# A change to a kernel

A Trainium2 kernel in raw Bass. Each change is traced through the code before it is run; then its result is given, and at the end why.

## The inputs

From the reference program:

~~~python
D_MODEL = 2048
BATCH = 1
SEQ = 256
DEPTH = 2
N_MIXERS = 2
N_ATTN_LAYERS = (DEPTH + 1) // 2
N_CONV_LAYERS = DEPTH // 2
HEAD_DIM = 128
N_HEADS = D_MODEL // HEAD_DIM
N_KV_HEADS = 4
N_REP = N_HEADS // N_KV_HEADS
IDX_HEADS = 16
IDX_DIM = 64
TOPK_MAX = 256
Q_BLOCK = 128
CONV_WIDTH = 3
FFN_HIDDEN = int(math.ceil(8 * D_MODEL / 3 / 256) * 256)
ROPE_THETA = 10000.0
RMS_EPS = 1e-6
Q_COLS = N_HEADS * HEAD_DIM
KV_COLS = N_KV_HEADS * HEAD_DIM
QI_COLS = IDX_HEADS * IDX_DIM
ATTN_IN_COLS = Q_COLS + 2 * KV_COLS + QI_COLS + IDX_DIM + IDX_HEADS
ATTN_SPLITS = (Q_COLS, Q_COLS + KV_COLS, Q_COLS + 2 * KV_COLS,
               Q_COLS + 2 * KV_COLS + QI_COLS, Q_COLS + 2 * KV_COLS + QI_COLS + IDX_DIM)
kernel_name = "hybrid_dsa_shortconv_swiglu"
_drawn_inputs = setup_inputs
def setup_inputs(seed: int = 0) -> dict:
    key = jax.random.key(seed)
    ks = jax.random.split(key, 16)
    f32 = jnp.float32
    def w(k, shape, fan_in):
        return jax.random.normal(k, shape, f32) * (fan_in ** -0.5)
    def gain(k, shape):
        return 1.0 + 0.02 * jax.random.normal(k, shape, f32)
    na, nc = N_ATTN_LAYERS, N_CONV_LAYERS
    return {
        "x": jax.random.normal(ks[0], (BATCH, SEQ, D_MODEL), f32),
        "attn_norm": gain(ks[1], (na, D_MODEL)),
        "attn_w_in": w(ks[2], (na, D_MODEL, ATTN_IN_COLS), D_MODEL),
        "attn_q_norm": gain(ks[3], (na, HEAD_DIM)),
        "attn_k_norm": gain(ks[4], (na, HEAD_DIM)),
        "attn_w_out": w(ks[5], (na, N_HEADS * HEAD_DIM, D_MODEL), N_HEADS * HEAD_DIM),
        "conv_norm": gain(ks[6], (nc, D_MODEL)),
        "conv_w_in": w(ks[7], (nc, D_MODEL, 3 * D_MODEL), D_MODEL),
        "conv_w": w(ks[8], (nc, CONV_WIDTH, D_MODEL), CONV_WIDTH),
        "conv_w_out": w(ks[9], (nc, D_MODEL, D_MODEL), D_MODEL),
        "ffn_norm": gain(ks[10], (DEPTH, D_MODEL)),
        "ffn_w_gate": w(ks[11], (DEPTH, D_MODEL, FFN_HIDDEN), D_MODEL),
        "ffn_w_up": w(ks[12], (DEPTH, D_MODEL, FFN_HIDDEN), D_MODEL),
        "ffn_w_down": w(ks[13], (DEPTH, FFN_HIDDEN, D_MODEL), FFN_HIDDEN),
    }
def setup_inputs(seed=0):
    import zlib
    import numpy as np
    out = dict(_drawn_inputs(seed))
    spreads = {}
    factors = {'attn_q_norm': 8.0, 'attn_k_norm': 8.0, 'conv_norm': 2.828, 'ffn_norm': 3.277}
    for name, (base, spread) in spreads.items():
        noise = np.random.default_rng([zlib.crc32(name.encode()), seed]).standard_normal(out[name].shape)
        drawn = base * np.exp(spread * noise) if base else spread * noise
        out[name] = jnp.asarray(drawn.astype(out[name].dtype))
    for name, factor in factors.items():
        out[name] = (out[name] * factor).astype(out[name].dtype)
    return out
~~~

## The kernel

This version passes the check below. Parts that the changes do not touch are left out, as marked.

~~~python
from contextlib import ExitStack
import numpy as np
import concourse.bass as bass
from concourse import mybir
from concourse.alu_op_type import AluOpType as ALU
ACT = mybir.ActivationFunctionType
F32 = mybir.dt.float32
F32R = mybir.dt.float32r
AX_X = mybir.AxisListType.X
P = 128
TOK = 256
D = 2048
KT = D // P
HEADS, KV, REP, HD = 16, 4, 4, 128
IH, ID = 16, 64
F = 5632
FT = F // P
TOPK = 64
EPS = 1e-6
RING = 4
SLOT = 1024
WIDE, NARROW = 512, 256
# ... lines 23 to 29 left out
S_AO = S_QKV + KV * 12
# ... lines 31 to 33 left out
S_CO = S_CV + 8 * 12
S_GU1 = S_CO + 4 * 8
S_DN1 = S_GU1 + (FT // 4) * 16
S_END = S_DN1 + 4 * 22
def trunk(nc, x, attn_w_in, attn_w_out, conv_w_in, conv_w_out, w_gate, w_up, w_down,
          gains, head_gains, conv_taps, tables, mats, bounds, out):
    with ExitStack() as ctx:
        def sb(name, shape, dt=F32, stack=ctx):
            return stack.enter_context(nc.sbuf_tensor(name, shape, dt))
        def sem(name):
            return ctx.enter_context(nc.semaphore(name))
        stage = sb("stage", [P, RING, SLOT])
        w_hi = sb("w_hi", [P, RING, SLOT], F32R)
        w_lo = sb("w_lo", [P, RING, SLOT], F32R)
        xs = sb("xs", [P, KT, 2 * TOK], F32R)
        res = sb("res", [P, KT, TOK])
# ... lines 50 to 53 left out
        cross = sb("cross", [P, 4, TOK])
        total = sb("total", [P, 4, TOK])
# ... lines 56 to 94 left out
        hs = sb("hs", [P, FT, 2 * TOK], F32R, stack=whole)
        whole.close()
        rows = [buf[:, :, :].rearrange("p (a b) t -> p a (b t)", a=2) for buf in (square, sums, gated, cross)]
# ... lines 98 to 102 left out
        ps = ctx.enter_context(nc.psum_tensor("ps", [P, 8, 512], F32))
        COS_H, SIN_H, COS_I, SIN_I = (tab[:, i, :] for i in range(4))
        ps_heads = ps[:, 4:7, :].rearrange("p b c -> p (b c)")
        IDENT, MEAN_D = (mat[:, i, :] for i in range(2))
        MEAN_H, ROT_H, ROT_I, DUP, DUP_ROT = (mat_a[:, i, :] for i in range(5))
# ... lines 108 to 111 left out
        loaded = [sem(f"loaded{i}") for i in range(RING)]
        v_loaded = [sem(f"v_loaded{i}") for i in range(RING)]
        hi_done = sem("hi_done")
        lo_done = sem("lo_done")
        slot_used = sem("slot_used")
# ... lines 117 to 120 left out
        res_added = sem("res_added")
# ... lines 122 to 185 left out
        gate_summed = sem("gate_summed")
# ... lines 187 to 189 left out
        up_summed = sem("up_summed")
        up_scaled = sem("up_scaled")
        hidden_done = sem("hidden_done")
        hidden_hi = sem("hidden_hi")
        hidden_ready = sem("hidden_ready")
        cv_cross = sem("cv_cross")
        cv_summed = sem("cv_summed")
        cv_scaled = sem("cv_scaled")
        zeros_set = sem("zeros_set")
        z_ready = sem("z_ready")
        tap_step = sem("tap_step")
        y_done = sem("y_done")
        y_hi = sem("y_hi")
# ... lines 203 to 212 stand in the diff
        def per_tile(ap, width):
            return ap.unsqueeze(2).to_broadcast([P, ap.shape[1], width])
        index_scores = prob[:, :].rearrange("p (h c) -> p h c", h=4)
        def chunk(a, h):
            return slice(P * h, P * (h + 1)) if a == 0 else slice(512 + TOK * h, 512 + TOK * (h + 1))
        def heads(ap, a):
            return (ap[:, 0:512] if a == 0 else ap[:, 512:1536]).rearrange("p (h c) -> p h c", h=4)
        def merged(*steps):
            out = {}
            for part_steps in steps:
                for at, some in part_steps.items():
                    out[at] = out.get(at, []) + some
            return out
        X_BANKS = (2, 6)
# ... lines 227 to 229 left out
        X_GAINED = (gated, total)
# ... lines 231 to 233 left out
        def _(sp):
            def load(n, pos, rows_of, width):
                k = rows_of.shape[0] // P
                if not isinstance(n, int) or n >= RING:
                    sp.wait_ge(lo_done, n - (RING - 1))
                dst = stage[:, pos, 0:k * width].rearrange("p (k n) -> p k n", k=k)
                sp.dma_start(dst, rows_of.rearrange("(k p) n -> p k n", p=P)).then_inc(loaded[pos], 16)
            def load_block(n, w, base, col, width, tiles):
                per = SLOT // width if width >= NARROW else 4
                for s in range(tiles // per):
                    load(n + s, s % RING, w[s * per * P:(s + 1) * per * P, base:][:, bass.ds(col, width)], width)
            def load_x(j):
                sp.dma_start(xin[:, :, WIDE * j:WIDE * (j + 1)],
                             x[:, WIDE * j:WIDE * (j + 1)].rearrange("(a p) n -> p a n", p=P)).then_inc(in_x[j], 16)
            sp.dma_start(mat.ap(), mats[:, 0:2, :]).then_inc(in_ident, 16)
# ... lines 249 to 251 left out
            for c in range(4):
                rows_of = w_in[c * WIDE:(c + 1) * WIDE, D + 2 * KV * HD:]
                load(S_KI + 2 * c, 2 * c % RING, rows_of[:, IH * ID:IH * ID + ID + IH], ID + IH)
                load(S_KI + 2 * c + 1, (2 * c + 1) % RING, rows_of[:, 0:NARROW], NARROW)
                if c < 2:
                    load_x(c + 2)
            with sp.Fori(1, 4) as i:
                load_block(S_QI + 4 * i, w_in, D + 2 * KV * HD, NARROW * i, NARROW, KT)
            with sp.Fori(0, KV) as g:
                n = S_QKV + 12 * g
                for s in range(4):
                    rows4 = slice(s * 4 * P, (s + 1) * 4 * P)
                    sp.wait_ge(lo_done, n + s - (RING - 1))
                    dst = stage[:, s, :].rearrange("p (k n) -> p k n", k=4)
                    for side, arrived in ((0, loaded[s]), (1, v_loaded[s])):
                        src = w_in[rows4, D + side * KV * HD:][:, bass.ds(HD * g, HD)]
                        sp.dma_start(dst[:, :, side * HD:(side + 1) * HD],
                                     src.rearrange("(k p) n -> p k n", p=P)).then_inc(arrived, 16)
                load_block(n + 4, w_in, 0, WIDE * g, NARROW, KT)
                load_block(n + 8, w_in, NARROW, WIDE * g, NARROW, KT)
            def load_wide(first, w, tiles):
                slots = tiles // 2
                with sp.Fori(0, 2) as i:
                    for u in range(2):
                        for s in range(slots):
                            load(first + 2 * slots * i + u * slots + s, (u * slots + s) % RING,
                                 w[s * 2 * P:(s + 1) * 2 * P, WIDE * u:][:, bass.ds(2 * WIDE * i, WIDE)], WIDE)
            def load_ffn(first, layer):
                with sp.Fori(0, FT // 4) as i:
                    load_block(first + 16 * i, w_gate[layer], 0, WIDE * i, WIDE, KT)
                    load_block(first + 16 * i + 8, w_up[layer], 0, WIDE * i, WIDE, KT)
            load_wide(S_AO, attn_w_out, KT)
            load_ffn(S_GU0, 0)
            load_wide(S_DN0, w_down[0], FT)
            with sp.Fori(0, 8) as i:
                for u, base in enumerate((D, 2 * D, 0)):
                    col = NARROW * i if u < 2 else (P * i) * 2
                    load_block(S_CV + 12 * i + 4 * u, conv_w_in, base, col, NARROW, KT)
# ... lines 290 to 304 stand in the diff
            def stream(n, banks, width, tiles, moving, ready=None, count=P, place=0, after=None,
                       only=None, every=1):
                per = SLOT // width if width >= NARROW else 4
                step = width if width >= NARROW else count
                for s in only or range(tiles // per):
                    pe.wait_ge(lo_done, n + every * s + 1)
                    for kk in range(per):
                        k = s * per + kk
                        if ready is not None:
                            ready(k)
                        rhs = moving(k)
                        for m in range((width + P - 1) // P):
                            at = slice(kk * step + m * P, kk * step + m * P + count)
                            bank = ps[0:count, banks[m], :]
                            slot = (place + every * s) % RING
                            full = (bank, w_hi[:, slot, at], rhs)
                            low = (bank[:, TOK:], w_lo[:, slot, at], rhs[:, 0:TOK])
                            last = k == tiles - 1
                            if last:
                                pe.matmul(*low, start=False, stop=False)
                                mm = pe.matmul(*full, start=False, stop=True)
                            else:
                                pe.matmul(*full, start=k == 0, stop=False)
                                mm = pe.matmul(*low, start=False, stop=False)
                    mm.then_inc(slot_used, 1)
                    for other in (after or {}).get(s, ()):
                        other()
            low_banks, high_banks = (0, 1, 2, 3), (4, 5, 6, 7)
            def xs_tile(k):
                return xs[:, k, :]
            def hs_tile(k):
                return hs[:, k, :]
            def xs_wait(stage_no):
                def ready(k):
                    if k % 4 == 0:
                        pe.wait_ge(xs_ready, 4 * stage_no + k // 4 + 1)
                return ready
# ... lines 342 to 345 left out
            def turn_x(j):
                pe.wait_ge(in_x[j], 16)
                if j >= 2:
                    pe.wait_ge(res_added, j - 1)
                for m in range(4):
                    for a in range(2):
                        at = TOK * (m % 2) + P * a
                        mm = pe.transpose(ps[:, X_BANKS[j % 2] + m // 2, at:at + P],
                                          xin[:, a, (4 * j + m) * P:(4 * j + m + 1) * P], IDENT)
                mm.then_inc(x_turned, 1)
            def ki_turn():
# ... lines 357 to 360 left out
                for a in range(2):
                    mm = pe.transpose(ps[:, 5, a * P:a * P + 80], kiwi[0:80, a * P:(a + 1) * P], IDENT[0:80, 0:80])
                mm.then_inc(ki_turned, 1)
            def qi_turn(i):
# ... lines 365 to 369 left out
                for m in range(2):
                    mm = pe.matmul(ps[:, 7, m * TOK:(m + 1) * TOK], ROT_I, total[:, m, :], start=True, stop=True)
                mm.then_inc(qi_turned, 1)
            def score_heads(i):
# ... lines 374 to 377 left out
                for h in range(4):
                    half = slice(ID * (h % 2), ID * (h % 2) + ID)
                    for a, (c0, c1) in enumerate(COLS):
                        mm = pe.matmul(ps[:, 4 + h, c0:c1], qir[half, h // 2, a * P:(a + 1) * P],
                                       kir[half, 0:c1 - c0], start=True, stop=True)
                mm.then_inc(score_made, 1)
            for j in range(3):
                turn_x(j)
            for c in range(4):
                stream(S_KI, (4,), ID + IH, KT, xs_tile, xs_wait(0), count=ID + IH, only=(c,), every=2)
# ... lines 388 to 390 left out
            pe.wait_ge(res_added, 4)
            stream(S_QI + 4, (2, 3), NARROW, KT, xs_tile,
                   after={0: [lambda: stat(0)], 2: [lambda: qi_turn(0)], 3: [ki_turn]})
            pe.wait_ge(qi_summed, 2)
            stream(S_QI + 8, (0, 1), NARROW, KT, xs_tile,
                   after={1: [lambda: score_heads(0)], 2: [lambda: qi_turn(1)]})
            pe.wait_ge(qi_summed, 3)
            stream(S_QI + 12, (2, 3), NARROW, KT, xs_tile,
                   after={0: [lambda: score_heads(1)], 2: [lambda: qi_turn(2)]})
            def turn_kvq(g):
# ... lines 401 to 404 left out
                for a in range(2):
                    mm = pe.transpose(ps[:, 5, a * P:(a + 1) * P], raw[:, 1, a * P:(a + 1) * P], IDENT)
                mm.then_inc(v_made, 1)
                pe.wait_ge(q_gained, 2 * g + 1)
                for m in range(2):
                    mm = pe.matmul(ps[:, 6, m * TOK:(m + 1) * TOK], ROT_H, gated[:, m, :], start=True, stop=True)
                mm.then_inc(q_turned, 1)
            def turn_q23(p):
                pe.wait_ge(q_gained, 2 * p + 2)
                for m in range(2):
                    mm = pe.matmul(ps[:, 7, m * TOK:(m + 1) * TOK], ROT_H, gated[:, 2 + m, :], start=True, stop=True)
                mm.then_inc(q_turned, 1)
            def vars_q(p):
                pe.wait_ge(q_squared, 2 * p + 2)
                pe.wait_ge(v_ready, p + 1)
                for a in range(2):
                    for h in range(REP):
                        mm = pe.matmul(ps[:, 5, 4 * a + h:4 * a + h + 1], square[:, h, a * P:(a + 1) * P],
                                       MEAN_H[:, 0:1], start=True, stop=True)
                mm.then_inc(q_var, 1)
            def logits(p):
# ... lines 426 to 428 left out
                for a, (c0, c1) in enumerate(COLS):
                    for h in range(REP):
                        mm = pe.matmul(ps_heads[:, chunk(a, h)], qr[:, h, a * P:(a + 1) * P], kr[:, 0:c1 - c0],
                                       start=True, stop=True)
                    mm.then_inc(s_made, 1)
            def turn_prob(p):
                for a, blocks in enumerate((range(4), range(4, 12))):
                    pe.wait_ge(prob_ready, 2 * p + a + 1)
                    for c in blocks:
                        mm = pe.transpose(ps_heads[:, c * P:(c + 1) * P], prob[:, c * P:(c + 1) * P], IDENT)
                    mm.then_inc(pt_made, 1)
# ... lines 440 to 473 left out
            last = KV - 1
            for j in range(4):
# ... lines 476 to 479 left out
                else:
                    pe.wait_ge(res_added, 3 + j)
                stream(S_AO + 8 * j, (low_banks, high_banks)[j % 2], WIDE, KT, hs_tile, None if j else ao_ready,
                       after=None if j else {0: [lambda: turn_q23(last), lambda: vars_q(last)],
                                             1: [lambda: logits(last)],
                                             4: [lambda: turn_prob(last), lambda: outputs(last)]})
            def project(first, q, tiles, waits, ready=None):
                slots = tiles // 2
                with pe.Fori(0, 2) as i:
                    for u in range(2):
                        waits(u)
                        pe.wait_ge(res_added, 4 * q + 2 * i + u - 1)
                        stream(first + 2 * slots * i + slots * u, (low_banks, high_banks)[u], WIDE, tiles,
                               hs_tile, ready, place=slots * u % RING)
            def ffn(layer, first, q):
                def body(i, first_time):
# ... lines 496 to 498 left out
                    else:
                        pe.wait_ge(gate_summed, fb)
                    stream(first + 16 * i, low_banks, WIDE, KT, xs_tile, xs_wait(q) if first_time else None,
                           after={6: [lambda: stat(q)]} if first_time else None)
                    if first_time:
                        pe.wait_ge(stat_root, q + 1)
                    else:
                        pe.wait_ge(up_summed, fb)
                    stream(first + 16 * i + 8, high_banks, WIDE, KT, xs_tile)
                body(0, True)
                with pe.Fori(1, FT // 4) as i:
                    body(i, False)
            def down(layer, first, q):
                blocks = (FT // 4) * (layer + 1)
                def waits(u):
                    pe.wait_ge(up_summed if u else gate_summed, blocks)
                def ready(k):
                    if k in (0, FT - 4):
                        pe.wait_ge(hidden_ready, blocks if k else blocks - 1)
                project(first, q, FT, waits, ready)
            ffn(0, S_GU0, 1)
            down(0, S_DN0, 2)
            def conv(i, first_time):
# ... lines 522 to 526 left out
                stream(n, (0, 1), NARROW, KT, xs_tile, xs_wait(2) if first_time else None)
                if not first_time:
                    pe.wait_ge(cv_summed, 3 * i - 1)
                stream(n + 4, (2, 3), NARROW, KT, xs_tile)
                if first_time:
                    stat(2)
                else:
                    pe.wait_ge(cv_summed, 3 * i)
                stream(n + 8, (4, 5), NARROW, KT, xs_tile)
            conv(0, True)
            with pe.Fori(1, 8) as i:
                conv(i, False)
            def co_waits(u):
                pe.wait_ge(cv_summed, 23 + u)
            def y_wait(k):
                if k in (0, KT - 2):
# ... lines 543 to 572 stand in the diff
                for j in range(at, at + slots):
                    n = first + per_loop * i + j
                    act.wait_ge(loaded[j % RING], 16 * ((first + j) // RING + 1) + 16 * (per_loop // RING) * i)
                    if first + j >= RING:
                        act.wait_ge(slot_used, n - (RING - 1))
                    nc.scalar.activation(w_hi[:, j % RING, :], stage[:, j % RING, :], ACT.Copy).then_inc(hi_done, 1)
            def take_cross(banks, dst, n_done, sem_out, count=P):
                act.wait_ge(slot_used, n_done)
                b0, b1 = banks
                nc.scalar.activation(dst, ps[0:count, b0:b1, TOK:], ACT.Copy).then_inc(sem_out, 1)
            def stat(no):
                act.wait_ge(stat_made, no + 1)
                act.wait_ge(const_set, 2)
                nc.scalar.activation(rms[:, :], ps[:, 7, 0:TOK], ACT.Sqrt, bias=eps[:, 0:1]).then_inc(stat_root, 1)
            def res_square(rb):
                act.wait_ge(res_added, rb + 1)
# ... lines 589 to 591 left out
                nc.scalar.activation(square[:, :, :], res[:, j4:j4 + 4, :], ACT.Square).then_inc(res_squared, 1)
            def res_high(rb):
                act.wait_ge(res_gained, rb + 1)
                j4 = 4 * (rb % 4)
                nc.scalar.activation(xs[:, j4:j4 + 4, 0:TOK], gated[:, :, :], ACT.Copy).then_inc(res_hi, 1)
            def steps_between(first, slots, steps, per_loop=0, i=0, at=0):
                for j in range(slots):
                    split(first, 1, per_loop, i, at + j)
                    for step in steps.get(j, ()):
                        step()
            act.dma_start(gain.ap(), gains).then_inc(in_gain, 16)
            def x_copy(j):
                act.wait_ge(x_turned, j + 1)
                b = X_BANKS[j % 2]
                nc.scalar.activation(res[:, 4 * j:4 * j + 4, :].rearrange("p m t -> p (m t)"),
                                     ps[:, b:b + 2, :].rearrange("p b c -> p (b c)"), ACT.Copy).then_inc(res_added, 1)
            x_copy(0)
            for j in range(4):
# ... lines 610 to 612 left out
                nc.scalar.activation(xs[:, 4 * j:4 * j + 4, 0:TOK], X_GAINED[j % 2][:, :, :],
                                     ACT.Copy).then_inc(res_hi, 1)
                for n in (2 * j, 2 * j + 1):
                    act.wait_ge(loaded[n % RING], 16 * (n // RING + 1))
                    if n >= RING:
                        act.wait_ge(slot_used, n - (RING - 1))
                    w = START_WIDTHS[n % 2]
                    nc.scalar.activation(w_hi[:, n % RING, 0:w], stage[:, n % RING, 0:w], ACT.Copy).then_inc(hi_done, 1)
# ... lines 621 to 625 left out
            def ki_halves():
                act.wait_ge(slot_used, 7)
                nc.scalar.activation(cross[0:80, 0, :], ps[0:80, 4, TOK:], ACT.Copy).then_inc(ki_cross, 1)
            def weights_of_heads():
                act.wait_ge(ki_turned, 1)
                nc.scalar.activation(wt[:, :, :], ps[:, 5, 0:TOK].rearrange("p (a c) -> p a c", a=2)[:, :, ID:ID + IH],
                                     ACT.Copy, scale=IH ** -0.5 * ID ** -0.5).then_inc(wt_ready, 1)
# ... lines 633 to 645 left out
            def gain_k(g):
# ... lines 647 to 653 left out
                nc.scalar.activation(k_gn[:, :], raw[:, 0, :], ACT.Copy, scale=hgain[:, 1:2]).then_inc(k_gained, 1)
# ... lines 655 to 668 left out
            def values(p):
                act.wait_ge(v_made, p + 1)
                nc.scalar.activation(vt[:, :, :], ps[:, 5, 0:TOK].rearrange("p (a c) -> p a c", a=2),
                                     ACT.Copy).then_inc(v_ready, 1)
# ... lines 673 to 683 left out
            def copy_pt(p):
                for a, (c0, c1) in enumerate(((0, 512), (512, 1536))):
                    act.wait_ge(pt_made, 2 * p + a + 1)
                    nc.scalar.activation(pt[:, c0:c1], ps_heads[:, c0:c1], ACT.Copy).then_inc(pt_copied, 1)
            def out_high(p):
                for a in range(2):
                    act.wait_ge(o_made, 2 * p + a + 1)
                    nc.scalar.activation(hs[:, bass.ds(4 * p, 4), a * P:(a + 1) * P],
                                         ps[:, 4 + a, :].rearrange("p (h q) -> p h q", h=4), ACT.Copy).then_inc(o_hi, 1)
# ... lines 693 to 695 left out
            def head_steps(p, at):
                steps = ([lambda: qkv_halves(p, 2)], [lambda: root_k(p), lambda: gain_q(p, 1), lambda: values(p)],
# ... lines 698 to 714 left out
            low_banks, high_banks = (0, 4), (4, 8)
            def res_steps(rb, n_done, last=False):
                def halves():
                    act.wait_ge(res_added, rb)
                    take_cross((low_banks, high_banks)[rb % 2], cross[:, :, :], n_done, res_cross)
                if last:
                    return {3: [halves]}
                if rb % 4 == 3:
                    return {3: [halves], 4: [lambda: res_high(rb), lambda: res_square(rb)]}
                return {3: [halves], 4: [lambda: res_square(rb)], 5: [lambda: res_high(rb)]}
            def project(first, q, tiles, before):
                slots = tiles // 2
                for j in range(4):
                    steps_between(first, slots, before, at=slots * j)
                    before = res_steps(4 * q + j, first + slots * (j + 1), last=q == 4)
                return before
            def hidden_tiles(fb):
                return hs[:, bass.ds(4 * fb, 4), 0:TOK]
            def gate_steps(fb, done, n_done):
                def halves():
                    if done or not isinstance(fb, int) or fb:
                        act.wait_ge(up_summed, fb + done)
                    take_cross(low_banks, cross[:, :, :], n_done, gate_cross)
                def silu():
                    act.wait_ge(gate_scaled, fb + done + 1)
                    nc.scalar.activation(gated[:, :, :], gated[:, :, :], ACT.Silu).then_inc(gate_silu, 1)
                return {11: [halves], 12: [silu]}
            def up_steps(fb, done, n_done):
                def halves():
                    act.wait_ge(gate_summed, fb + done + 1)
                    take_cross(high_banks, cross[:, :, :], n_done, up_cross)
                def high():
                    act.wait_ge(hidden_done, fb + done + 1)
                    nc.scalar.activation(hidden_tiles(fb), total[:, :, :], ACT.Copy).then_inc(hidden_hi, 1)
                return {3: [halves], 4: [high]}
            def ffn(layer, first, q, before):
                done = FT // 4 * layer
                steps_between(first, 16, before | {10: [lambda: stat(q)]} | gate_steps(0, done, first + 8))
                with act.Fori(1, FT // 4) as i:
                    steps = up_steps(i - 1, done, first + 16 * i) | gate_steps(i, done, first + 16 * i + 8)
                    steps_between(first, 16, steps, 16, i)
                return up_steps(FT // 4 - 1, done, first + 16 * (FT // 4))
            def conv_steps(i, u, n_done):
                def halves():
                    if isinstance(i, int) and i == 0 and u == 0:
                        act.wait_ge(res_added, 12)
                    else:
                        act.wait_ge(cv_summed, 3 * i + u)
                    take_cross((2 * u, 2 * u + 2), cross[:, 0:2, :], n_done, cv_cross)
                def high():
                    act.wait_ge(y_done, i + 1)
                    nc.scalar.activation(hs[:, bass.ds(2 * i, 2), 0:TOK], total[:, 0:2, :], ACT.Copy).then_inc(y_hi, 1)
                return {(7, 11, 3)[u]: [halves]} | ({4: [high]} if u == 2 else {})
            def conv(before):
                steps_between(S_CV, 12, before | conv_steps(0, 0, S_CV + 4) | {10: [lambda: stat(2)]}
                              | conv_steps(0, 1, S_CV + 8))
                with act.Fori(1, 8) as i:
                    n = S_CV + 12 * i
                    steps_between(S_CV, 12, conv_steps(i - 1, 2, n) | conv_steps(i, 0, n + 4)
                                  | conv_steps(i, 1, n + 8), 12, i)
                return conv_steps(7, 2, S_CO)
            before = project(S_AO, 1, KT, last_head_steps)
            before = ffn(0, S_GU0, 1, before)
            before = project(S_DN0, 2, FT, before)
            before = conv(before)
            before = project(S_CO, 3, KT, before)
# ... lines 781 to 798 stand in the diff
            def split(first, slots, per_loop=0, i=0, at=0):
                for j in range(at, at + slots):
                    n = first + per_loop * i + j
                    dve.wait_ge(hi_done, n + 1)
                    p = j % RING
                    tt(w_lo[:, p, :], stage[:, p, :], f32(w_hi[:, p, :]), ALU.subtract).then_inc(lo_done, 1)
            def steps_between(first, slots, steps, per_loop=0, i=0, at=0):
                for j in range(slots):
                    split(first, 1, per_loop, i, at + j)
                    for step in steps.get(j, ()):
                        step()
            def stat_sum_step(no):
                dve.wait_ge(sums_done, 4 * no + 4)
                nc.vector.tensor_reduce(colsum[:, :], sums[:, :, :].rearrange("p m t -> p t m"), AX_X,
                                        ALU.add).then_inc(stat_sum, 1)
# ... lines 814 to 816 left out
            def res_gain(rb):
                dve.wait_ge(res_added, rb + 1)
                q, j = divmod(rb, 4)
                tt(gated[:, :, :], res[:, 4 * j:4 * j + 4, :], per_tile(gain[:, q, 4 * j:4 * j + 4], TOK),
# ... lines 821 to 826 left out
            def res_sums(rb):
                dve.wait_ge(res_squared, rb + 1)
                if rb % 4:
                    dve.wait_ge(sums_done, rb)
                    tt(sums[:, :, :], sums[:, :, :], square[:, :, :], ALU.add).then_inc(sums_done, 1)
                else:
                    nc.vector.tensor_copy(sums[:, :, :], square[:, :, :]).then_inc(sums_done, 1)
            def res_steps(rb):
                q, j = divmod(rb, 4)
                bank = 4 * (rb % 2)
                def add():
                    dve.wait_ge(res_cross, rb - 3)
                    tt(total[:, :, :], ps[:, bank:bank + 4, 0:TOK], cross[:, :, :], ALU.add).then_inc(res_summed, 1)
                    dve.wait_ge(res_summed, rb - 3)
                    now = res[:, 4 * j:4 * j + 4, :]
                    tt(now, now, total[:, :, :], ALU.add).then_inc(res_added, 1)
                if q == 4:
                    return {3: [add]}
                steps = {3: [add], 4: [lambda: res_gain(rb)], 5: [lambda: res_low(rb)],
                         6: [lambda: res_sums(rb)]}
                if j == 3:
                    return {3: [add, lambda: res_gain(rb)], 4: [lambda: res_low(rb)],
                            5: [lambda: res_sums(rb), lambda: stat_sum_step(q)]}
                return steps
            def project(first, q, tiles, before):
                slots = tiles // 2
                for j in range(4):
                    steps_between(first, slots, before, at=slots * j)
                    before = res_steps(4 * q + j)
                return before
            def x_gain(j):
                dve.wait_ge(res_added, j + 1)
# ... lines 859 to 864 left out
            for j in range(4):
# ... lines 866 to 870 left out
                for n in (2 * j, 2 * j + 1):
                    dve.wait_ge(hi_done, n + 1)
                    p, w = n % RING, START_WIDTHS[n % 2]
                    tt(w_lo[:, p, 0:w], stage[:, p, 0:w], f32(w_hi[:, p, 0:w]), ALU.subtract).then_inc(lo_done, 1)
            dve.wait_ge(in_small, 80)
            def ki_sum():
                dve.wait_ge(ki_cross, 1)
                tt(kiwi[0:80, :], ps[0:80, 4, 0:TOK], cross[0:80, 0, :], ALU.add).then_inc(qi_summed, 1)
# ... lines 879 to 882 left out
            def ki_rope():
# ... lines 884 to 888 left out
                tt(kir[:, :], kir[:, :], k_sq[:, :], ALU.add).then_inc(ki_ready, 1)
                nc.vector.memset(score[:, :], 0.0).then_inc(score_step, 1)
            def qi_sum(i):
# ... lines 892 to 896 left out
                tt(two, ps[:, b0:b1, 0:TOK], cross[:, 0:2, :], ALU.add).then_inc(qi_summed, 1)
# ... lines 898 to 901 left out
            def qi_rope(i):
# ... lines 903 to 909 left out
                tt(qir[:, :, :], gated[:, 0:2, :], square[:, 0:2, :], ALU.add).then_inc(qi_ready, 1)
            def add_scores(i):
                dve.wait_ge(wt_ready, 1)
                dve.wait_ge(rel_done, i + 1)
                for h in range(4):
                    for a, (c0, c1) in enumerate(COLS):
                        dve.wait_ge(score_step, 8 * i + max(1, 2 * h + a))
                        nc.vector.scalar_tensor_tensor(score[:, c0:c1], index_scores[:, h, c0:c1],
                                                       wt[:, a, 4 * i + h:4 * i + h + 1], score[:, c0:c1],
                                                       ALU.mult, ALU.add).then_inc(score_step, 1)
# ... lines 920 to 933 left out
            def make_mask():
# ... lines 935 to 938 left out
                nc.vector.tensor_scalar(mask[:, :], mask[:, :], DROP, None, ALU.add).then_inc(top_step, 1)
                top(TOPK // 2 + 3)
                tt(mask[:, :], mask[:, :], bound[:, 1, :], ALU.min).then_inc(mask_ready, 1)
            def qkv_sum(g, u):
# ... lines 943 to 951 left out
                tt(two, ps[:, b0:b1, 0:TOK], cross[:, 0:2, :], ALU.add).then_inc(qkv_summed, 1)
                dve.wait_ge(qkv_summed, 3 * g + u + 1)
                tt(two, two, bcast(rstd[:, :], 2), ALU.mult).then_inc(qkv_scaled, 1)
            def rope_k(p):
# ... lines 956 to 960 left out
                tt(kr[:, :], kr[:, :], k_sq[:, :], ALU.add).then_inc(k_roped, 1)
# ... lines 962 to 968 left out
            def rope_q(p):
                dve.wait_ge(q_cos, p + 1)
                dve.wait_ge(q_sin, 2 * p + 2)
                tt(qr[:, :, :], qr[:, :, :], sums[:, :, :], ALU.add).then_inc(q_ready, 1)
            def logit(p):
# ... lines 974 to 977 left out
                for a, (c0, c1) in enumerate(COLS):
                    dve.wait_ge(s_made, 2 * p + a + 1)
                    for h in range(REP):
                        nc.vector.scalar_tensor_tensor(prob[:, chunk(a, h)], ps_heads[:, chunk(a, h)],
                                                       q_rt[:, a, h:h + 1], mask[:, c0:c1],
                                                       ALU.mult, ALU.add).then_inc(logit_ready, 1)
# ... lines 984 to 993 left out
            def out_low(p):
                tiles = bass.ds(4 * p, 4)
                for a in range(2):
                    dve.wait_ge(o_hi, 2 * p + a + 1)
                    tt(hs[:, tiles, TOK + a * P:TOK + (a + 1) * P], ps[:, 4 + a, :].rearrange("p (h q) -> p h q", h=4),
                       f32(hs[:, tiles, a * P:(a + 1) * P]), ALU.subtract).then_inc(o_read, 1)
            def kv_q01_steps(g):
                return {7: [lambda: qkv_sum(g, 0)], 11: [lambda: qkv_sum(g, 1)]}
            def head_steps(p, at):
                steps = ([lambda: qkv_sum(p, 2)], [lambda: rope_k(p), lambda: sin_q(p, 0)],
# ... lines 1004 to 1025 left out
            def gate_sum(fb, done):
                dve.wait_ge(gate_cross, fb + done + 1)
                tt(gated[:, :, :], ps[:, 0:4, 0:TOK], cross[:, :, :], ALU.add).then_inc(gate_summed, 1)
            def gate_scale(fb, done):
                dve.wait_ge(gate_summed, fb + done + 1)
                tt(gated[:, :, :], gated[:, :, :], bcast(rstd[:, :], 4), ALU.mult).then_inc(gate_scaled, 1)
            def up_sum(fb, done):
                dve.wait_ge(up_cross, fb + done + 1)
                tt(total[:, :, :], ps[:, 4:8, 0:TOK], cross[:, :, :], ALU.add).then_inc(up_summed, 1)
                dve.wait_ge(up_summed, fb + done + 1)
                tt(total[:, :, :], total[:, :, :], bcast(rstd[:, :], 4), ALU.mult).then_inc(up_scaled, 1)
                dve.wait_ge(up_scaled, fb + done + 1)
                dve.wait_ge(gate_silu, fb + done + 1)
                tt(total[:, :, :], total[:, :, :], gated[:, :, :], ALU.mult).then_inc(hidden_done, 1)
            def hidden_low(fb, done):
                dve.wait_ge(hidden_hi, fb + done + 1)
                tiles = bass.ds(4 * fb, 4)
                tt(hs[:, tiles, TOK:], total[:, :, :], f32(hs[:, tiles, 0:TOK]), ALU.subtract).then_inc(hidden_ready, 1)
# ... lines 1044 to 1047 left out
            def ffn(layer, first, q, before):
                done = FT // 4 * layer
# ... lines 1050 to 1053 left out
            def conv_sum(i, u):
                dst = gated if u == 0 else total
                dve.wait_ge(cv_cross, 3 * i + u + 1)
                tt(dst[:, 0:2, :], ps[:, 2 * u:2 * u + 2, 0:TOK], cross[:, 0:2, :], ALU.add).then_inc(cv_summed, 1)
# ... lines 1058 to 1061 left out
            def conv_z(i):
# ... lines 1063 to 1065 left out
                tt(z[:, :, 2:TOK + 2], gated[:, 0:2, :], total[:, 0:2, :], ALU.mult).then_inc(z_ready, 1)
            def conv_taps(i, which):
                dve.wait_ge(z_ready, i + 1)
                for t in which:
                    for m in range(2):
# ... lines 1071 to 1074 left out
                        else:
                            dve.wait_ge(tap_step, 6 * i + 2 * t + m - 1)
                            ins = nc.vector.scalar_tensor_tensor(ytap[:, m, :], src, tap, ytap[:, m, :],
                                                                 ALU.mult, ALU.add)
                        ins.then_inc(tap_step, 1)
            def conv_gate(i):
                dve.wait_ge(cv_scaled, 3 * i + 3)
                dve.wait_ge(tap_step, 6 * i + 6)
                tt(total[:, 0:2, :], total[:, 0:2, :], ytap[:, :, :], ALU.mult).then_inc(y_done, 1)
            def conv_low(i):
                dve.wait_ge(y_hi, i + 1)
                tiles = bass.ds(2 * i, 2)
                tt(hs[:, tiles, TOK:], total[:, 0:2, :], f32(hs[:, tiles, 0:TOK]), ALU.subtract).then_inc(y_ready, 1)
# ... lines 1088 to 1094 left out
                        5: [lambda: conv_low(i)]}
            def conv(before):
                steps_between(S_CV, 12, before | {7: [lambda: conv_sum(0, 0)],
                                                  10: [lambda: rstd_step(2), lambda: conv_after_stat()]} | u_steps(0))
                with dve.Fori(1, 8) as i:
                    steps_between(S_CV, 12, b_steps(i - 1) | c_steps(i) | u_steps(i), 12, i)
                return b_steps(7)
            def conv_after_stat():
                dve.wait_ge(rstd_ready, 3)
                conv_scale(0, 0)
                nc.vector.memset(z[:, :, 0:2], 0.0).then_inc(zeros_set, 1)
            before = project(S_AO, 1, KT, last_head_steps)
            before = ffn(0, S_GU0, 1, before)
            before = project(S_DN0, 2, FT, before)
# ... lines 1109 to 1125 stand in the diff
            pool.memset(eps[:, 1:2], EPS * HD).then_inc(const_set, 1)
            for j in range(4):
                pool.wait_ge(res_squared, j + 1)
                if j:
                    pool.wait_ge(sums_done, j)
                    nc.gpsimd.tensor_tensor(sums[:, :, :], sums[:, :, :], square[:, :, :], ALU.add).then_inc(sums_done, 1)
                else:
                    nc.gpsimd.tensor_copy(sums[:, :, :], square[:, :, :]).then_inc(sums_done, 1)
            pool.wait_ge(in_small, 80)
            def cos_products(g):
                pool.wait_ge(k_gained, g + 1)
                if not isinstance(g, int):
                    pool.wait_ge(s_made, 2 * g)
                nc.gpsimd.tensor_tensor(kr[:, :], k_gn[:, :], COS_H, ALU.mult).then_inc(k_cos, 1)
# ... lines 1140 to 1144 left out
def shape_constants():
    tables = np.zeros((P, 4, TOK), np.float32)
    pos = np.arange(TOK, dtype=np.float32)
    for at, dim in ((0, HD), (2, ID)):
        inv = np.float32(1.0) / np.float32(10000.0) ** (np.arange(0, dim, 2, dtype=np.float32) / np.float32(dim))
        angle = (pos[None, :] * inv[:, None]).astype(np.float32).astype(np.float64)
        rows = np.arange(P) % (dim // 2)
        tables[:, at] = np.cos(angle)[rows]
        tables[:, at + 1] = np.sin(angle)[rows]
# ... lines 1154 to 1201 left out
~~~

## The check

Each version is built for the chip and then run in the instruction-level simulator with its race detector on. The run must end, and the outputs must be finite and agree with the reference within bounds. A version can fail by a data race, a semaphore race, a deadlock, NaN or inf, wrong values, a read of memory that it has not written, or a refusal by the build. The simulator fills memory that was never written with NaN and refuses most reads of bytes that still belong to an earlier tile.

## Change 1, to the kernel above

~~~diff
--- before.py
+++ after.py
@@ -203,10 +203,8 @@
         y_ready = sem("y_ready")
         row_made = sem("row_made")
         row_ready = sem("row_ready")
-        row_ready_dve = sem("row_ready_dve")
-        last_cross = sem("last_cross")
-        last_summed = sem("last_summed")
-        last_added = sem("last_added")
+        half_made = sem("half_made")
+        out_ready = sem("out_ready")
         stored = sem("stored")
         def bcast(ap, tiles):
             return ap.unsqueeze(1).to_broadcast([P, tiles, ap.shape[1]])
@@ -290,15 +288,13 @@
             load_wide(S_CO, conv_w_out, KT)
             load_ffn(S_GU1, 1)
             load_wide(S_DN1, w_down[1], FT)
-            for j in range(4):
+            for j in range(3):
                 cols = slice(WIDE * j, WIDE * (j + 1))
-                sp.wait_ge(row_ready, j + 1)
-                if j < 3:
-                    sp.dma_start(out[:, cols].rearrange("(a p) n -> p a n", p=P), rows[j]).then_inc(stored, 16)
-                else:
-                    sp.dma_start(out[0:P, cols], rows[j][:, 0, :]).then_inc(stored, 16)
-                    sp.wait_ge(row_ready_dve, 1)
-                    sp.dma_start(out[P:, cols], rows[j][:, 1, :]).then_inc(stored, 16)
+                sp.wait_ge(out_ready, j + 1)
+                sp.dma_start(out[:, cols].rearrange("(a p) n -> p a n", p=P), rows[j]).then_inc(stored, 16)
+            for a in range(2):
+                sp.wait_ge(out_ready, 4 + a)
+                sp.dma_start(out[a * P:(a + 1) * P, 3 * WIDE:], rows[3][:, a, :]).then_inc(stored, 16)
             sp.wait_ge(stored, 80)
         @block.tensor
         def _(pe):
@@ -543,30 +539,48 @@
                     pe.wait_ge(y_ready, 8 if k else 7)
             project(S_CO, 3, KT, co_waits, y_wait)
             ffn(1, S_GU1, 3)
-            def turn_rows(j, tiles):
-                b = 4 * (j % 2) if j < 3 else 0
-                for m in tiles:
+            def turn_rows(j):
+                pe.wait_ge(up_summed, 2 * (FT // 4))
+                if j >= 2:
+                    pe.wait_ge(row_ready, j - 1)
+                b = 4 + 2 * (j % 2)
+                for m in range(4):
                     for a in range(2):
                         mm = pe.transpose(ps[:, b + a, m * P:(m + 1) * P], res[:, 4 * j + m, a * P:(a + 1) * P], IDENT)
-                return mm
-            def turn_block(j):
-                pe.wait_ge(res_added, 17 + j)
-                turn_rows(j, range(4)).then_inc(row_made, 1)
+                mm.then_inc(row_made, 1)
             def hidden_wait(k):
                 if k in (0, FT - 4):
                     pe.wait_ge(hidden_ready, 2 * (FT // 4) if k else 2 * (FT // 4) - 1)
+            def stream_rows(j, ready=None, after=None):
+                n = S_DN1 + 22 * j
+                for s in range(22):
+                    pe.wait_ge(lo_done, n + s + 1)
+                    slot = (n + s) % RING
+                    for kk in range(2):
+                        k = 2 * s + kk
+                        if ready is not None:
+                            ready(k)
+                        cols = slice(kk * WIDE, (kk + 1) * WIDE)
+                        for a in range(2):
+                            bank = ps[:, 2 * j + a, :]
+                            x_hi = hs[:, k, a * P:(a + 1) * P]
+                            x_lo = hs[:, k, TOK + a * P:TOK + (a + 1) * P]
+                            pe.matmul(bank, x_hi, w_hi[:, slot, cols], start=k == 0, stop=False)
+                            pe.matmul(bank, x_hi, w_lo[:, slot, cols], start=False, stop=False)
+                            mm = pe.matmul(bank, x_lo, w_hi[:, slot, cols], start=False, stop=k == FT - 1)
+                            if j == 3 and k == FT - 1 and a == 0:
+                                mm.then_inc(half_made, 1)
+                    mm.then_inc(slot_used, 1)
+                    for other in (after or {}).get(s, ()):
+                        other()
             for j in range(4):
-                if j < 2:
-                    pe.wait_ge(up_summed if j else gate_summed, 2 * (FT // 4))
-                else:
-                    pe.wait_ge(row_ready, j - 1)
-                    pe.wait_ge(res_added, 15 + j)
-                stream(S_DN1 + 22 * j, (low_banks, high_banks)[j % 2], WIDE, FT, hs_tile, None if j else hidden_wait,
-                       place=22 * j % RING, after={9: [lambda: turn_block(j - 1)]} if j else None)
-            pe.wait_ge(row_ready, 3)
-            for half in range(2):
-                pe.wait_ge(last_added, half + 1)
-                turn_rows(3, (2 * half, 2 * half + 1)).then_inc(row_made, 1)
+                if j == 0:
+                    pe.wait_ge(gate_summed, 2 * (FT // 4))
+                elif j >= 2:
+                    pe.wait_ge(row_ready, 4)
+                stream_rows(j, None if j else hidden_wait,
+                            {6: [lambda: turn_rows(0), lambda: turn_rows(1)],
+                             12: [lambda: turn_rows(2), lambda: turn_rows(3)]} if j == 0 else None)
         @block.scalar
         def _(act):
             def split(first, slots, per_loop=0, i=0, at=0):
@@ -781,18 +795,14 @@
             before = ffn(1, S_GU1, 3, before)
             def row_copy(j):
                 act.wait_ge(row_made, j + 1)
-                b = 4 * (j % 2)
+                act.wait_ge(hidden_done, 2 * (FT // 4))
+                b = 4 + 2 * (j % 2)
                 nc.scalar.activation(rows[j], ps[:, b:b + 2, :], ACT.Copy).then_inc(row_ready, 1)
             for j in range(4):
-                steps_between(S_DN1, 22, merged(before, {12: [lambda: row_copy(j - 1)]} if j else {}), at=22 * j)
-                before = res_steps(16 + j, S_DN1 + 22 * (j + 1), last=True)
-            act.wait_ge(slot_used, S_END)
-            act.wait_ge(res_added, 19)
-            for half in range(2):
-                nc.scalar.activation(cross[:, 2 * half:2 * half + 2, :], ps[:, 4 + 2 * half:6 + 2 * half, TOK:],
-                                     ACT.Copy).then_inc(last_cross, 1)
-            act.wait_ge(row_made, 5)
-            nc.scalar.activation(rows[3][:, 0, :], ps[:, 0, :], ACT.Copy).then_inc(row_ready, 1)
+                steps = before if j else merged(before, {10: [lambda: row_copy(0), lambda: row_copy(1)],
+                                                         16: [lambda: row_copy(2), lambda: row_copy(3)]})
+                steps_between(S_DN1, 22, steps, at=22 * j)
+                before = {}
         @block.vector
         def _(dve):
             tt = nc.vector.tensor_tensor
@@ -1109,17 +1119,21 @@
             before = conv(before)
             before = project(S_CO, 3, KT, before)
             before = ffn(1, S_GU1, 3, before)
-            project(S_DN1, 4, FT, before)
-            for half in range(2):
-                tiles = slice(2 * half, 2 * half + 2)
-                dve.wait_ge(last_cross, half + 1)
-                tt(total[:, tiles, :], ps[:, 4 + 2 * half:6 + 2 * half, 0:TOK], cross[:, tiles, :],
-                   ALU.add).then_inc(last_summed, 1)
-                dve.wait_ge(last_summed, half + 1)
-                now = res[:, 12 + 2 * half:14 + 2 * half, :]
-                tt(now, now, total[:, tiles, :], ALU.add).then_inc(last_added, 1)
-            dve.wait_ge(row_made, 5)
-            nc.vector.tensor_copy(rows[3][:, 1, :], ps[:, 1, :]).then_inc(row_ready_dve, 1)
+            def out_sum(j, halves=slice(0, 2)):
+                dve.wait_ge(row_ready, j + 1)
+                if j < 3:
+                    dve.wait_ge(slot_used, S_DN1 + 22 * (j + 1))
+                elif halves.start == 0:
+                    dve.wait_ge(half_made, 1)
+                else:
+                    dve.wait_ge(slot_used, S_END)
+                banks = slice(2 * j + halves.start, 2 * j + halves.stop)
+                tt(rows[j][:, halves, :], rows[j][:, halves, :], ps[:, banks, :], ALU.add).then_inc(out_ready, 1)
+            for j in range(4):
+                steps_between(S_DN1, 22, before, at=22 * j)
+                before = {3: [lambda done=j: out_sum(done)]}
+            out_sum(3, slice(0, 1))
+            out_sum(3, slice(1, 2))
         @block.gpsimd
         def _(pool):
             pool.memset(eps[:, 0:1], EPS).then_inc(const_set, 1)
~~~

### Trace

1. The diff, hunk by hunk.
- Semaphores: `row_ready_dve`, `last_cross`, `last_summed` and `last_added` go; `half_made` and `out_ready` come.
- SP: three full stores and two half stores, gated by `out_ready` 1..5, with `stored` still expected at 80.
- PE: `turn_rows(j)` transposes `res` into banks `4 + 2*(j%2)` and the next; `stream_rows` makes token-major products in banks 2j and 2j+1; new waits on `gate_summed`, `up_summed` and `row_ready`.
- ACT: four `row_copy` calls in block 0 at local slots 10 and 16, into `rows` (square, sums, gated, cross); the tail is removed.
- DVE: `out_sum` adds PSUM into `rows[j]` in place; the old residual additions are removed.

2. SP counts. `out_ready` is incremented only by `out_sum`: j=0,1,2 give 1,2,3, and the two halves of block 3 give 4 and 5. SP waits 1,2,3 and then `4 + a`. Half a=0 reads `rows[3][:, 0, :]`, which is exactly what `out_sum(3, slice(0, 1))` wrote. Five DMAs of 16 make 80, so `sp.wait_ge(stored, 80)` can pass. The destination `out[a * P:(a + 1) * P, 3 * WIDE:]` is 128 by 512, as is the source.

3. Arithmetic of the product. `pe.matmul(bank, x_hi, w_hi[...])` has stationary [128 hidden, 128 tokens] and moving [128 hidden, 512 columns]. By the Trainium skill's matmul page the result is `lhsT.T @ rhs`: 128 tokens by 512 columns, one full bank of 2 KiB. `x_hi` is `hs[:, k, a*P:...]` and `x_lo` starts at TOK; `hidden_low` writes the low part to `TOK:`. The terms are hi·hi, hi·lo and lo·hi, the same three as in `stream` (`full` gives w_hi with both x parts, `low` gives w_lo with x_hi). All operands are F32R, written by ACT or DVE under F32R tiles. Operand sizes are 128 stationary columns and 512 moving columns.

4. Is the ring slot right? The old code used `(22*j + s) % RING`; the new one uses `(n + s) % RING` with n = S_DN1 + 22j. They agree only if S_DN1 is a multiple of 4. The first eight slots are 0..7 and the next block is `S_QI + 4`, so S_QI = 4 if S_KI = 0. From there the increments are 16, 48, 32, 176, 88, 96, 32 and 176, every one a multiple of 4. ACT's `split` also relies on this: it waits with `loaded[j % RING]` at `16 * ((first + j) // RING + 1)`. Block 1, s=0 has slot 22%4 = 2, and the load puts it at `(u * slots + s) % RING` = 2. The slot holds two k-tiles at columns 0:512 and 512:1024, matched by `kk * WIDE`. Closed.

5. Accumulation flags. For bank 2j+a the first matmul at k=0 has `start=True`, all others False; every one covers all 512 columns. The Trainium skill's PSUM page says a first matmul clears its whole bank on the written quadrants. Banks 2j and 2j+1 are different banks, so interleaving does no harm. Transposes at s=6 and 12 go to banks 4..7 while banks 0 and 1 accumulate. Bits left by transposes in bank 4 are cleared when j=2 starts. `stop` falls at k=43 on the last of three. Closed.

6. Bank ownership at the start. j=0 writes banks 0,1 after `gate_summed` 22 (2*11). `gate_sum` reads `ps[:, 0:4, 0:TOK]` after `gate_cross`, so ACT's read is behind it too. j=1 has no wait of its own: banks 2,3 fall under the same 22. `turn_rows` writes 4..7 after `up_summed` 22, whose instruction reads `ps[:, 4:8]` after `up_cross`. Closed.

7. Transposed rows against ACT reads. `turn_rows(0)` uses banks 4,5; `turn_rows(1)` 6,7; `turn_rows(2)` 4,5 again, after `row_ready` ≥ 1; `turn_rows(3)` 6,7 after ≥ 2. `row_copy(0)` reads 4:6 while PE may write 6,7: different banks. Blocks 2 and 3 of `stream_rows` wait `row_ready` 4, hence all copies are finished. Data: `res[:, 4j+m, a*P..]` transposed at `m*P` gives token a*128+p, column 512j+128m+c, matching the store. PE sees final `res` through `xs_wait(3)`: `res_added` 16 is waited by the gain that leads to `xs_ready`.

8. Can slots 6, 10, 12, 16 deadlock? ACT's split at j=10 needs `slot_used` ≥ S_DN1+7, which PE gives at s=6 before its transposes. ACT then waits `row_made` 1 and 2; PE gets there needing only `up_summed` 22, made by DVE from ACT's `halves` at local slot 3. PE runs on to s=10 with the splits available, then needs slot 11, which ACT splits after the copies. At s=12 PE waits `row_ready` 1 and 2, already given. ACT's split at 16 needs `slot_used` ≥ S_DN1+13, given by s=12; then `row_made` 3 and 4 follow. `row_copy` also waits `hidden_done` 22, made by DVE without any wait on rows. At s=20 (k=40) PE waits `hidden_ready` 22; the DVE code that places `hidden_low` is left out, but its `before` is run in block 0 just as earlier, and it needs only `hidden_hi` from ACT slot 4. No cycle.

9. Do the row copies overwrite live data? `cross` and `gated` are last read by the fb=10 DVE chain: `up_summed`, `up_scaled`, then `hidden_done`, each waited by the next. ACT's wait on `hidden_done` 22 covers both. `square` is read by the last `res_sums`, whose `sums_done` is waited by the reduce over `sums`; that goes to the statistics matmul and to ACT's `stat(3)` wait on `stat_made`. So square and sums are free. `high` reads `total`, which is not a row buffer.

10. DVE sums. For j=0, run at local slot 3 of block 1: waits `row_ready` 1 and `slot_used` S_DN1+22. Its preceding split of slot 25 needed ACT's split, itself waiting `slot_used` ≥ S_DN1+22, so no new block. It reads banks 0,1 while PE writes 2,3. Block 1's sum reads 2,3 against 4,5; block 2's sum 4,5 against 6,7. One PSUM input and one SBUF input: legal on VectorE, whose limit is one PSUM tensor. The in-place operand has identical input and output patterns. The lambda binds `done=j`, so late binding does not bite. `before` for block 0 stays the up steps.

11. Last block, the tightest place: `half_made` is attached to the a=0 third matmul at k=43, the last write to bank 6. The Trainium skill's TensorE page says matmuls complete in program order, so all bank 6 writes are finished. PE then writes bank 7 while DVE reads bank 6. The second half waits `slot_used` S_END = S_DN1+88, incremented by the a=1 matmul of s=21, a different `mm`. Would `slot_used` come early elsewhere? It sits after the kk loop, on the a=1, kk=1 matmul, behind every read of the slot. Closed.

12. Removed waits. `res_added` 17..19 and the `last_*` semaphores have no remaining use: ACT's `project` with q=4 and DVE's `project(S_DN1, ...)` are gone with them. `row_ready` is now incremented by ACT alone, four times; `row_made` by PE four times. No wait exceeds its total.

13. Weighing: no fault stands. The riskiest new access is the read of bank 6 beside writes to bank 7, closed by `dve.wait_ge(half_made, 1)`; next is the reuse of banks 4..7, closed by `pe.wait_ge(row_ready, 4)`. The residual risk lies in unprinted lines. The forecast is a pass.

Verdict before the run: it passes the check (chance of passing: 91 in 100).

### Result

The version passed the check. It also gave the right result on a Trainium2 chip.

## Why change 1 passed

A near version deadlocked:

~~~text
DeadlockException: Deadlock detected!
simulate(): machine quiescent with 52 timeline(s) still parked — deadlock:
  core 0 I-10499: parked on SemWait { wait: SyncWait { sync_type: semaphore, id: 117, ant_name: Some("slot_used"), wait_mode: sem_ge_imm, wait_value: Some(712), wait_reg: None }, receive_overhead_ns: 7 }
  core 0 I-10688: parked on SemWait { wait: SyncWait { sync_type: semaphore, id: 96, ant_name: Some("barrier_Pool_Activation_PE_DVE_SP_gather"), wait_mode: sem_ge_imm, wait_value: Some(4), wait_reg: None }, receive_overhead_ns: 8 }
[cut]
~~~

From that version to this one:

~~~diff
--- before.py
+++ after.py
@@ -1132,5 +1132,5 @@
             for j in range(4):
                 steps_between(S_DN1, 22, before, at=22 * j)
-                before = {3: [lambda: out_sum(j)]}
+                before = {3: [lambda done=j: out_sum(done)]}
             out_sum(3, slice(0, 1))
             out_sum(3, slice(1, 2))
~~~

The easiest place to break is the deferred sum in the DVE loop. `before` is filled in one trip of `for j in range(4)` and called by `steps_between` in the next, when `j` has already moved on. `{3: [lambda done=j: out_sum(done)]}` freezes the number of the finished block. In block 1 the DVE therefore waits for `slot_used` at `S_DN1 + 22 * (0 + 1)`, which PE reaches without any further split.

With `lambda: out_sum(j)`, the call in block 1 becomes `out_sum(1)`. From the printed strides, with S_KI taken as 0 (its line is left out), S_DN1 is 668, so it waits for 668 + 44 = 712, the value in the message (`slot_used`, `wait_value: Some(712)`). The parked I-10499 is likely that DVE wait; the message does not name the engine. At that point the DVE has split local slots 0 to 3 of block 1, so `lo_done` stands at 694. PE waits for `lo_done` 695 at s = 4 and cannot bring `slot_used` to 712. The DVE would have to produce the splits standing behind its own wait.

The rule comes from the code: Python reads a closure's variable when it is called, and the splits and the sum share one in-order instruction stream. The other risky place, bank 6 read while PE writes bank 7, is held by `half_made`. It sits on the last matmul into bank 6, and the Trainium skill's TensorE page says matmuls complete in program order.

The trace in hindsight. The forecast was right. Step 10 decided it: it saw that "The lambda binds `done=j`" and that slot 25's split already implies `slot_used` at S_DN1+22. Step 13 ranked bank 6 as the riskiest place instead, though the near version failed at the lambda. Step 12 is false in "ACT's `project` with q=4": ACT's removed code called `res_steps(16 + j, ...)` directly; only DVE called `project(S_DN1, 4, FT, before)`. Steps 8, 9 and 10 leaned on left-out lines, for where `hidden_low` is placed, the statistics matmul, and the DVE steps of block 0. The simulator run settles those doubts for the simulator; the correct result on the chip is separate evidence for that run.

To carry over. When a change defers a step to the next trip of a Python loop, check which value its closure reads when called, and put that number into the wait. A wait for progress that needs work later on the same engine's queue cannot end.
